# Attention heads processed in pairs: probability transposes and value products regrouped across Tensor, Scalar and Vector engines, with PSUM banks 5 to 7 reassigned

A Trainium2 kernel in raw Bass, reviewed for correctness before it was run.

## The reference

~~~python
import math
import jax, jax.numpy as jnp
from jax import lax
import numpy as np
D_MODEL = 1024
BATCH = 1
SEQ = 256
DEPTH = 1
N_Q_HEADS = 8
N_KV_HEADS = 4
GQA_GROUP = N_Q_HEADS // N_KV_HEADS
HEAD_DIM = 128
WINDOW = 128
BLOCK = 128
N_HALO = -(-WINDOW // BLOCK)
NEG_INF = -1e30
CONV_CH = D_MODEL
CONV_WIDTH = 31
CONV_PAD = (CONV_WIDTH - 1) // 2
CONV_IN_W = 2 * CONV_CH
Q_W = N_Q_HEADS * HEAD_DIM
KV_W = N_KV_HEADS * HEAD_DIM
GATE_W = 2 * D_MODEL
Q_OFF = CONV_IN_W
K_OFF = Q_OFF + Q_W
V_OFF = K_OFF + KV_W
G_OFF = V_OFF + KV_W
IN_WIDTH = G_OFF + GATE_W
N_GROUPS = 4
EXPERTS_PER_GROUP = 8
N_EXPERTS = N_GROUPS * EXPERTS_PER_GROUP
TOP_K = 2
EXPERT_HIDDEN = D_MODEL // 4
LN_EPS = 1e-5
DEEPNORM_ALPHA = (2.0 * DEPTH) ** 0.25
DEEPNORM_BETA = (8.0 * DEPTH) ** -0.25
kernel_name = "hybrid_conv_swa_hmoe_encoder"
def layer_norm(x, g, b):
    xf = x.astype(jnp.float32)
    mu = xf.mean(-1, keepdims=True)
    var = jnp.square(xf - mu).mean(-1, keepdims=True)
    return ((xf - mu) * lax.rsqrt(var + LN_EPS) * g + b).astype(x.dtype)
def conformer_conv(u, w_dw, b_dw, ln_g, ln_b, w_proj):
    a, gate = jnp.split(u, 2, axis=-1)
    h = a * jax.nn.sigmoid(gate)
    h = lax.conv_general_dilated(
        h, w_dw[:, None, :].astype(h.dtype), window_strides=(1,),
        padding=((CONV_PAD, CONV_PAD),),
        dimension_numbers=("NWC", "WIO", "NWC"),
        feature_group_count=CONV_CH) + b_dw
    h = jax.nn.silu(layer_norm(h, ln_g, ln_b))
    return h @ w_proj
def windowed_gqa(q, k, v, sink, slopes):
    B, S = q.shape[0], q.shape[1]
    nb = S // BLOCK
    span = (2 * N_HALO + 1) * BLOCK
    qb = q.reshape(B, nb, BLOCK, N_KV_HEADS, GQA_GROUP, HEAD_DIM)
    def band(t):
        tp = jnp.pad(t, ((0, 0), (N_HALO * BLOCK, N_HALO * BLOCK), (0, 0), (0, 0)))
        tp = tp.reshape(B, nb + 2 * N_HALO, BLOCK, N_KV_HEADS, HEAD_DIM)
        return jnp.concatenate([tp[:, o:o + nb] for o in range(2 * N_HALO + 1)], axis=2)
    kb, vb = band(k), band(v)
    s = jnp.einsum("bnqhgd,bnshd->bnhgqs", qb, kb,
                   preferred_element_type=jnp.float32) * (HEAD_DIM ** -0.5)
    qi = jnp.arange(BLOCK)[:, None]
    kj = jnp.arange(span)[None, :]
    rel = kj - N_HALO * BLOCK - qi
    kpos = jnp.arange(nb)[:, None, None] * BLOCK - N_HALO * BLOCK + kj
    valid = (jnp.abs(rel) <= WINDOW)[None] & (kpos >= 0) & (kpos < S)
    dist = jnp.abs(rel).astype(jnp.float32)
    alibi = -slopes.reshape(N_KV_HEADS, GQA_GROUP)[:, :, None, None] * dist
    s = jnp.where(valid[None, :, None, None], s + alibi, NEG_INF)
    sk = sink.astype(jnp.float32).reshape(N_KV_HEADS, GQA_GROUP)[:, :, None, None]
    m = jnp.maximum(s.max(-1, keepdims=True), sk)
    p = jnp.exp(s - m)
    p = p / (p.sum(-1, keepdims=True) + jnp.exp(sk - m))
    o = jnp.einsum("bnhgqs,bnshd->bnqhgd", p.astype(v.dtype), vb)
    return o.reshape(B, S, Q_W).astype(q.dtype)
def hierarchical_moe(x, w_rg, b_rg, w_re, b_re, w_gate_up, w_down):
    B, S, D = x.shape
    t = x.reshape(B * S, D)
    g_logits = (t @ w_rg + b_rg).astype(jnp.float32)
    g_prob = jax.nn.softmax(g_logits, axis=-1)
    g_idx = jnp.argmax(g_logits, axis=-1)
    g_w = jnp.take_along_axis(g_prob, g_idx[:, None], axis=-1)
    e_logits = (t @ w_re + b_re).astype(jnp.float32).reshape(-1, N_GROUPS, EXPERTS_PER_GROUP)
    e_in = jnp.take_along_axis(e_logits, g_idx[:, None, None], axis=1)[:, 0]
    e_prob = jax.nn.softmax(e_in, axis=-1)
    top_w, top_i = lax.top_k(e_prob, TOP_K)
    top_w = top_w / top_w.sum(-1, keepdims=True)
    expert_id = g_idx[:, None] * EXPERTS_PER_GROUP + top_i
    weight = g_w * top_w
    comb = (jax.nn.one_hot(expert_id, N_EXPERTS, dtype=jnp.float32) * weight[..., None]).sum(1)
    out = jnp.zeros((B * S, D), jnp.float32)
    for e in range(N_EXPERTS):
        hg, hu = jnp.split(t @ w_gate_up[e], 2, axis=-1)
        out = out + comb[:, e:e + 1] * ((jax.nn.silu(hg) * hu) @ w_down[e])
    return out.astype(x.dtype).reshape(B, S, D)
def setup_inputs(seed: int = 0) -> dict:
    key = jax.random.key(seed)
    ks = jax.random.split(key, 24)
    L, D = DEPTH, D_MODEL
    f32 = jnp.float32
    def nrm(k, shape, scale):
        return jax.random.normal(k, shape, f32) * scale
    x = nrm(ks[0], (BATCH, SEQ, D), 1.0)
    w_in = nrm(ks[1], (L, D, IN_WIDTH), D ** -0.5)
    w_in = w_in.at[:, :, V_OFF:V_OFF + KV_W].multiply(DEEPNORM_BETA)
    return {
        "x": x,
        "w_in": w_in,
        "b_gate": nrm(ks[2], (L, GATE_W), 0.02),
        "w_dw": nrm(ks[3], (L, CONV_WIDTH, CONV_CH), CONV_WIDTH ** -0.5),
        "b_dw": nrm(ks[4], (L, CONV_CH), 0.02),
        "conv_ln_g": 1.0 + nrm(ks[5], (L, CONV_CH), 0.02),
        "conv_ln_b": nrm(ks[6], (L, CONV_CH), 0.02),
        "w_conv_proj": nrm(ks[7], (L, CONV_CH, D), CONV_CH ** -0.5),
        "attn_sink": nrm(ks[8], (L, N_Q_HEADS), 0.5),
        "w_attn_proj": nrm(ks[9], (L, Q_W, D), Q_W ** -0.5),
        "w_out": nrm(ks[10], (L, D, D), D ** -0.5 * DEEPNORM_BETA),
        "ln1_g": 1.0 + nrm(ks[11], (L, D), 0.02),
        "ln1_b": nrm(ks[12], (L, D), 0.02),
        "w_router_group": nrm(ks[13], (L, D, N_GROUPS), D ** -0.5),
        "b_router_group": nrm(ks[14], (L, N_GROUPS), 0.01),
        "w_router_expert": nrm(ks[15], (L, D, N_EXPERTS), D ** -0.5),
        "b_router_expert": nrm(ks[16], (L, N_EXPERTS), 0.01),
        "w_gate_up": nrm(ks[17], (L, N_EXPERTS, D, 2 * EXPERT_HIDDEN), D ** -0.5),
        "w_down": nrm(ks[18], (L, N_EXPERTS, EXPERT_HIDDEN, D), EXPERT_HIDDEN ** -0.5 * DEEPNORM_BETA),
        "ln2_g": 1.0 + nrm(ks[19], (L, D), 0.02),
        "ln2_b": nrm(ks[20], (L, D), 0.02),
    }
def reference(x, w_in, b_gate, w_dw, b_dw, conv_ln_g, conv_ln_b, w_conv_proj, attn_sink,
              w_attn_proj, w_out, ln1_g, ln1_b, w_router_group, b_router_group,
              w_router_expert, b_router_expert, w_gate_up, w_down, ln2_g, ln2_b):
    B, S, _ = x.shape
    slopes = jnp.exp2(-8.0 * jnp.arange(1, N_Q_HEADS + 1, dtype=jnp.float32) / N_Q_HEADS)
    for l in range(DEPTH):
        proj = x @ w_in[l]
        conv_u = proj[..., :Q_OFF]
        q = proj[..., Q_OFF:K_OFF].reshape(B, S, N_Q_HEADS, HEAD_DIM)
        k = proj[..., K_OFF:V_OFF].reshape(B, S, N_KV_HEADS, HEAD_DIM)
        v = proj[..., V_OFF:G_OFF].reshape(B, S, N_KV_HEADS, HEAD_DIM)
        gates = jax.nn.sigmoid(proj[..., G_OFF:] + b_gate[l])
        g_conv, g_attn = gates[..., :D_MODEL], gates[..., D_MODEL:]
        conv_out = conformer_conv(conv_u, w_dw[l], b_dw[l], conv_ln_g[l], conv_ln_b[l], w_conv_proj[l])
        attn_out = windowed_gqa(q, k, v, attn_sink[l], slopes) @ w_attn_proj[l]
        mixed = (g_conv * conv_out + g_attn * attn_out) @ w_out[l]
        x = layer_norm(DEEPNORM_ALPHA * x + mixed, ln1_g[l], ln1_b[l])
        moe = hierarchical_moe(x, w_router_group[l], b_router_group[l], w_router_expert[l],
                               b_router_expert[l], w_gate_up[l], w_down[l])
        x = layer_norm(DEEPNORM_ALPHA * x + moe, ln2_g[l], ln2_b[l])
    return x
_drawn_inputs = setup_inputs
def setup_inputs(seed=0):
    import zlib
    import numpy as np
    out = dict(_drawn_inputs(seed))
    spreads = {}
    factors = {'b_gate': 8.0,
     'b_dw': 7.782,
     'conv_ln_g': 8.0,
     'conv_ln_b': 8.0,
     'attn_sink': 42.046,
     'b_router_group': 5.963,
     'b_router_expert': 17.347,
     'ln2_g': 8.122,
     'ln2_b': 8.38}
    for name, (base, spread) in spreads.items():
        noise = np.random.default_rng([zlib.crc32(name.encode()), seed]).standard_normal(out[name].shape)
        drawn = base * np.exp(spread * noise) if base else spread * noise
        out[name] = __import__('jax').numpy.asarray(drawn.astype(out[name].dtype))
    for name, factor in factors.items():
        out[name] = (out[name] * factor).astype(out[name].dtype)
    return out
~~~

## The kernel before

This version passed the check below.

Parts that the change does not touch are left out, as marked.

~~~python
from contextlib import ExitStack
import concourse.bass as bass
import numpy as np
from concourse import mybir
F32 = mybir.dt.float32
F32R = mybir.dt.float32r
I32 = mybir.dt.int32
ALU = mybir.AluOpType
ACT = mybir.ActivationFunctionType
X_AXIS = mybir.AxisListType.X
P = 128
D = 1024
SEQ = 256
HEADS, KV_HEADS = 8, 4
CONV_WIDTH = 31
PAD = (CONV_WIDTH - 1) // 2
WINDOW = 128
GROUPS, PER_GROUP = 4, 8
EXPERTS = GROUPS * PER_GROUP
HIDDEN = D // 4
LN_EPS = 1e-5
ALPHA = 2.0 ** 0.25
SCALE = float(P) ** -0.5
FAR = 3e32
NEVER = 1e30
NO_LOGIT = -8e30
KT = D // P
TT = SEQ // P
HT = HIDDEN // P
LOGITS = GROUPS + EXPERTS
HALF_ROWS = P // 2
NEEDLES = 8
HALF = 512
ORDER = [c for i in range(KT) for c in (i, KT + i)]
ORDER += list(range(16, 32)) + list(range(40, 48)) + list(range(32, 40))
N_IN = len(ORDER)
B_ATTN, B_CONV, B_OUT = N_IN, N_IN + KT, N_IN + 2 * KT
N_BLOCKS = N_IN + 3 * KT
Q_BLOCK, V_BLOCK, GATE_BLOCK = 16, 28, 32
WARM_START, WARM_ROUTE, WARM_PLACE, WARM_END = 3, 7, 1, 5
RAW = 4
SPLIT = 2
PSUM_PAIRS = 3
DVE_TAPS = KT * CONV_WIDTH
def taps_in(b):
    if b < 20:
        return 6 + (b + 1) % 2
    if b < 30:
        return 7
    if b < 34:
        return 0
    return 4 if b == 34 else 10 if b < 39 else 8
B_MEAN, B_VAR = 44, B_ATTN
B_SILU = 52
B_NORM = 36
OVER_FREE = 61
NATIVE = (0, 1)
def split_block(n):
    return [b for b in range(N_BLOCKS) if b not in NATIVE][n]
def splits_before(b):
    return b - sum(n < b for n in NATIVE)
WIN = 64
PAIRS = EXPERTS // 2
WINDOWS = SEQ // WIN
ROUTED = 2 * SEQ
SLOTS = 4
GU_N = KT * 2 * HIDDEN
GU_HALF = GU_N // 2
WD_N = HT * D
SLOT_N = GU_N + WD_N
EXTRA, GU_HOMES = SLOTS, SLOTS + 2
LATE, FIRST, WD_HOMES = SLOTS, SLOTS + 2, SLOTS + 4
RING = 3
# ... lines 74 to 83 left out
C_IDENT, C_TRI, C_IOTA = 0, P, 2 * P
C_RANK4 = C_IOTA + ROUTED
C_TOKEN = C_RANK4 + GROUPS
C_END = C_TOKEN + TT
A_BGATE = 0
A_WDW = 16
A_BDW = A_WDW + KT * CONV_WIDTH
A_LNG = A_BDW + KT
A_LNB = A_LNG + KT
A_LN1 = A_LNB + KT
A_END = A_LN1 + 2 * KT
R_BIAS, R_SINK, R_END = 0, LOGITS, LOGITS + HEADS
# ... lines 96 to 107 left out
def encoder_kernel(nc, first, x, consts, dists, chan, rows, w_in, w_attn, w_conv, w_out, ln1, ln2, w_router,
                   w_gate_up, w_down, out):
    with ExitStack() as ctx:
        def sb(name, shape, dt=F32):
            return ctx.enter_context(nc.sbuf_tensor(name, shape, dt))
        def sem(name):
            return ctx.enter_context(nc.semaphore(name))
# ... lines 115 to 124 left out
        pT_at = nc.sbuf_base
        pT = sb("pT", [P, 2, TT, SEQ])
        sig_at = nc.sbuf_base
        sig = sb("sig", [P, 2, SEQ])
# ... lines 129 to 132 left out
        a_at = nc.sbuf_base
        a_hi, a_lo = sb("a_hi", [P, KT, SEQ], F32R), sb("a_lo", [P, KT, SEQ], F32R)
        w_hi = sb("w_hi", [P, SPLIT, D], F32R)
        w_lo_at = nc.sbuf_base
# ... lines 137 to 139 left out
        eps = sb("eps", [P, 1])
        small = sb("small", [P, 8, 2 * HEADS])
        stat = sb("stat", [P, TT, 2, 6])
        mv = sb("mv", [P, TT, 5])
# ... lines 144 to 159 left out
        acc = carve(KT * SEQ).rearrange("p (i t) -> p i t", i=KT)
        qT = carve(HEADS * SEQ).rearrange("p (i t) -> p i t", i=HEADS)
        v_sb = carve(TT * KV_HEADS * P).rearrange("p (t n) -> p t n", t=TT)
        prob = carve(HEADS * TT * SEQ).rearrange("p (h t n) -> p h t n", h=HEADS, t=TT)
        dist = carve(TT * SEQ)
        assert at[0] <= 2 * SLOT_N
# ... lines 166 to 210 left out
        gat = [gat_sb[:, i, :, :] for i in range(2)]
        swished, h_sb = pT[:, 1, 0, :], pT[:, 1, 1, :]
        warm = pT[:, 0, 0, :]
        hT = kT[:, 0, :].rearrange("p (k n) -> p k n", k=HT)
        std_diagonal = sig[:, 0, P:2 * P]
        tri_r, ones_r, onehot = sums_sb[:, 0, :], sums_sb[:, 1, :], onehot_sb[:]
        info = [info_sb[:, i, :, :] for i in range(2)]
        info_parts = [info_sb[:, i, :, 1:5].rearrange("p t (j n) -> p t j n", n=2) for i in range(2)]
        weight_hi, weight_lo = weight_sb[:, 0, :, :], weight_sb[:, 1, :, :]
        token = [kT[:, 1, 32 + i:33 + i] for i in range(2)]
        weight = [kT[:, 1, 34 + i:35 + i] for i in range(2)]
        both_parts = kT[:, 1, 36:38]
        more_place = kT[:, 1, 40:40 + 2 * TT].rearrange("p (t j) -> p t j", t=TT)
        ident = con[:, C_IDENT:C_IDENT + P]
        tri = con[:, C_TRI:C_TRI + P]
        iota = con[:, C_IOTA:C_IOTA + ROUTED]
        rank4 = con[:, C_RANK4:C_RANK4 + GROUPS]
        bank = [ctx.enter_context(nc.psum_tensor(f"bank{i}", [P, HALF], F32)) for i in range(8)]
        pair_bank = bank[0:3]
        score_bank = bank[6:8]
        t_bank, o_bank = bank[5], [bank[6], bank[7]]
        tap_bank, rstd_bank = bank[3], bank[7]
        mean_bank, var_bank, total_bank = bank[4][:, 0:SEQ], bank[4][:, SEQ:2 * SEQ], bank[4][:].rearrange(
            "p (a t) -> p a t", a=2)
        square_bank = bank[3][:].rearrange("p (a t) -> p a t", a=2)
        out_bank = [bank[3], bank[4], bank[5], bank[6]]
        first_choice = choice_sb[:]
        first_bank = [bank[1], bank[2], bank[3], bank[6]]
        part_bank = [bank[7][:, 384:512], bank[1][:, 0:P]]
        logit_bank = bank[7][:, 0:TT * LOGITS].rearrange("p (t n) -> p t n", t=TT)
        lg = bank[7][:, P:P + TT * LOGITS].rearrange("p (t n) -> p t n", t=TT)
        group_key = rg[:, 2, :, :]
        largest = bank[7][:, 224:224 + TT * NEEDLES].rearrange("p (t n) -> p t n", t=TT)
        first_place = bank[7][:, 240:240 + TT * 4].rearrange("p (t n) -> p t n", t=TT)
        marked = bank[7][:, 256:256 + TT * (EXPERTS + NEEDLES)].rearrange("p (t n) -> p t n", t=TT)
        wr_bank = bank[5][:, 0:2 * LOGITS].rearrange("p (a n) -> p a n", a=2)
        turned_bank = [bank[0], bank[1], bank[2], bank[3]]
        y_bank, turn_bank = [bank[1], bank[2]], bank[7]
        s_first = [sem(f"s_first{k}") for k in range(KT)]
# ... lines 250 to 264 left out
        denominators_done = sem("denominators_done")
        scores_done, scores_read = sem("scores_done"), sem("scores_read")
        neg_max_done, exp_done, sink_in, sink_exp = (
            sem(n) for n in ("neg_max_done", "exp_done", "sink_in", "sink_exp"))
        prob_ready, p_turned, p_copied = sem("prob_ready"), sem("p_turned"), sem("p_copied")
        pv_done, o_hi_done, o_lo_done = sem("pv_done"), sem("o_hi_done"), sem("o_lo_done")
        attn_gated, conv_gated, merged = sem("attn_gated"), sem("conv_gated"), sem("merged")
        m_hi_done, m_lo_done = sem("m_hi_done"), sem("m_lo_done")
# ... lines 273 to 343 left out
        def _(sp):
# ... lines 345 to 359 left out
            for b in range(3, N_BLOCKS):
# ... lines 361 to 381 left out
                if b == OVER_FREE:
                    sp.wait_ge(silu_done, KT)
                    sp.wait_ge(c_lo_done, KT)
                    sp.wait_ge(pv_done, HEADS)
                if OVER_FREE <= b < OVER_FREE + 8 and (b - OVER_FREE) % 2 == 0:
                    load_half(2 + (b - OVER_FREE) // 4, (b - OVER_FREE) // 2 % 2)
# ... lines 388 to 494 left out
        def _(act):
            def split_hi(b, halves=(0, 1)):
                n = splits_before(b)
                for h in halves:
# ... lines 499 to 505 left out
                    elif n >= SPLIT:
                        act.wait_ge(block_done, split_block(n - SPLIT) + 1)
                    nc.scalar.copy(w_hi[:, n % SPLIT, m], raw[:, raw_of(b), m]).then_inc(w_hi_done, 1)
            def evacuate(q):
                src = pair_bank[q % PSUM_PAIRS]
# ... lines 511 to 515 left out
                elif V_BLOCK // 2 <= q < GATE_BLOCK // 2:
                    act.wait_ge(block_done, GATE_BLOCK)
                    nc.scalar.copy(v_sb[:, q - V_BLOCK // 2, :], src[:]).then_inc(qkv_copied, 1)
                elif q < GATE_BLOCK // 2:
                    n = 2 * (q - Q_BLOCK // 2)
                    dst = qT[:, n:n + 2, :] if n < HEADS else kT[:, n - 8:n - 6, :]
                    nc.scalar.copy(dst, src[:].rearrange("p (a t) -> p a t", a=2)).then_inc(qkv_copied, 1)
                elif q < N_IN // 2:
                    if q == GATE_BLOCK // 2:
# ... lines 525 to 531 left out
                elif q >= B_CONV // 2:
                    m = q - B_CONV // 2
                    act.wait_ge(merged, m + 1)
                    nc.scalar.copy(a_hi[:, 2 * m:2 * m + 2, :], gates[:, 2 * m:2 * m + 2, :]).then_inc(m_hi_done, 1)
            def exponentials(h):
                act.wait_ge(neg_max_done, h // 2 + 1)
                for t in range(TT):
                    ins = nc.scalar.activation(prob[:, h, t, :], prob[:, h, t, :], ACT.Exp, scale=SCALE,
                                               bias=small[:, 1, TT * h + t:TT * h + t + 1],
                                               accum_out=small[:, 2, TT * h + t:TT * h + t + 1])
                ins.then_inc(exp_done, 1)
            def normalize(h):
                for t in range(TT):
                    ins = nc.scalar.mul(prob[:, h, t, :], prob[:, h, t, :], small[:, 7, TT * h + t:TT * h + t + 1])
                ins.then_inc(prob_ready, 1)
            def copy_pT(h):
                act.wait_ge(p_turned, h + 1)
                if h >= 2:
                    act.wait_ge(pv_done, h - 1)
                nc.scalar.copy(pT[:, h % 2, :, :], t_bank[:].rearrange("p (a t) -> p a t", a=2)).then_inc(p_copied, 1)
            def split_o(h):
                act.wait_ge(pv_done, h + 1)
                nc.scalar.copy(a_hi[:, h, :], o_bank[h % 2][:, 0:SEQ]).then_inc(o_hi_done, 1)
            def conv_silu(tiles):
                act.wait_ge(x_lo_done, KT)
                act.wait_ge(block_done, N_IN)
                for i in tiles:
                    act.wait_ge(scaled, i // 2 + 1)
                    g, c = par[:, A_LNG + i:A_LNG + i + 1], par[:, A_LNB + i:A_LNB + i + 1]
                    nc.scalar.activation(x_hi[:, i, :], acc[:, i, :], ACT.Silu, scale=g, bias=c)
                    nc.scalar.activation(acc[:, i, :], acc[:, i, :], ACT.Silu, scale=g, bias=c).then_inc(silu_done, 1)
            act.wait_ge(warm_set, 1)
            nc.scalar.activation(sig[:, 0, 0:1], warm[:, 0:1], ACT.Sigmoid).then_inc(table_loaded, 1)
            act.wait_ge(table_loaded, 1)
            for k in range(KT):
                act.wait_ge(s_first[k], 16)
                nc.scalar.copy(x_hi[:, k, :], xT_raw[:, k, :]).then_inc(x_hi_done, 1)
                if k in (5, 7):
                    split_hi(2, ((k - 5) // 2,))
            for b in range(3, N_BLOCKS):
                if b != B_NORM:
                    split_hi(b)
                if 32 <= b <= 35:
                    for h in (2 * (b - 32), 2 * (b - 32) + 1):
                        exponentials(h)
                        if b == 35:
                            split_hi(B_NORM, (h % 2,))
                    if b == 35:
                        act.wait_ge(sink_in, 1)
                        nc.scalar.activation(small[:, 4, :], small[:, 3, :], ACT.Exp).then_inc(sink_exp, 1)
                if b % 2 and b >= 3:
                    q = (b - 3) // 2
                    if q < B_OUT // 2 and q != V_BLOCK // 2:
                        if q == V_BLOCK // 2 + 1:
                            evacuate(q - 1)
                        evacuate(q)
                if b == B_NORM:
                    act.wait_ge(denominators_done, 1)
                if B_NORM <= b < B_NORM + HEADS:
                    normalize(b - B_NORM)
                if 39 <= b < 39 + HEADS:
                    copy_pT(b - 39)
                if 40 <= b < 40 + HEADS:
                    split_o(b - 40)
                if b == B_VAR:
                    for m in range(0, KT, 2):
                        act.wait_ge(centered, m // 2 + 1)
                        nc.scalar.activation(square[:, m:m + 2, :], acc[:, m:m + 2, :],
                                             ACT.Square).then_inc(squared, 1)
                if b == B_VAR + 3:
                    act.wait_ge(var_done, 1)
                    act.wait_ge(consts_set, 4)
                    nc.scalar.activation(sig[:, 0, :], var_bank, ACT.Sqrt, bias=eps[:, 0:1]).then_inc(std_done, 1)
                    nc.scalar.activation(mv[:, 0, 3:4], eps[:, 0:1], ACT.Silu)
                if B_SILU <= b < B_SILU + KT // 2:
                    conv_silu(range(2 * (b - B_SILU), 2 * (b - B_SILU) + 2))
            def deviation(t, norms=0):
                act.wait_ge(ln_var, norms + t + 1)
                nc.scalar.activation(mv[:, t, 2:3], mv[:, t, 1:2], ACT.Sqrt, bias=eps[:, 0:1]).then_inc(ln_std, 1)
            def copy_r(n, t, c):
                act.wait_ge(out_done, n + 1)
                nc.scalar.copy(xt[:, t, c * HALF:(c + 1) * HALF], out_bank[2 * t + c][:]).then_inc(r_copied, 1)
            def copy_rT(n, t, c):
                act.wait_ge(r_turned, n + 1)
                nc.scalar.copy(x1T[:, 4 * c:4 * c + 4, t * P:(t + 1) * P],
                               turned_bank[n][:].rearrange("p (a t) -> p a t", a=4)).then_inc(rT_by_act, 1)
            def normalize_rows(t, c):
# ... lines 619 to 621 left out
            def split_x1(t, c):
                m = slice(c * HALF, (c + 1) * HALF)
                nc.scalar.copy(x1_hi[:, t, m], xt[:, t, m]).then_inc(x1_hi_done, 1)
            nc.scalar.activation(sig[:, 0, 0:1], eps[:, 0:1], ACT.Sqrt)
            for n, (t, c) in enumerate(((0, 0), (1, 0), (0, 1), (1, 1))):
# ... lines 627 to 643 left out
            def copy_info(p, u):
                act.wait_ge(info_done, p + 1)
                if from_pair(p, 2):
                    act.wait_ge(h_ready, p - 1)
                    act.wait_ge(scatter_built, p - 1)
                nc.scalar.copy(token[u], info_out(p)[:, 0:1])
                for j in range(2):
                    rows_j = slice(j * WIN, (j + 1) * WIN)
# ... lines 652 to 659 left out
            def copy_hT(p):
                act.wait_ge(h_turned, p + 1)
                if from_pair(p, 1):
                    act.wait_ge(down_done, 2 * p)
                nc.scalar.copy(hT, turn_bank[:, 0:HT * P].rearrange("p (k n) -> p k n", k=HT)).then_inc(hT_copied, 1)
            def split_y_hi(p):
                for c in range(2):
# ... lines 667 to 669 left out
                    whole = is_pair(p, PAIRS - 1) and c == 1
                    nc.scalar.copy(y_last if whole else y_hi[:, c * HALF:(c + 1) * HALF],
                                   y_bank[c][:]).then_inc(y_hi_done, 1)
            def copy_sorted():
# ... lines 674 to 730 left out
        def _(dve):
# ... lines 732 to 799 left out
            def evacuate(q):
# ... lines 801 to 813 left out
                elif q >= B_CONV // 2:
# ... lines 815 to 822 left out
                    dve.wait_ge(m_hi_done, m + 1)
                    nc.vector.tensor_tensor(a_lo[:, 2 * m:2 * m + 2, :], g,
                                            a_hi[:, 2 * m:2 * m + 2, :].bitcast(F32),
                                            ALU.subtract).then_inc(m_lo_done, 1)
            def take_scores(h):
                dve.wait_ge(scores_done, h + 1)
                slope = 2.0 ** (-8.0 * (h + 1) / HEADS)
                nc.vector.scalar_tensor_tensor(prob[:, h, :, :].rearrange("p t n -> p (t n)"), dist, -slope / SCALE,
                                               score_bank[h % 2][:], ALU.mult, ALU.add).then_inc(scores_read, 1)
                if h % 2:
                    dve.wait_ge(scores_read, h + 1)
                    n = TT * (h - 1)
                    chained(nc.vector.tensor_reduce(small[:, 0, n:n + 4],
                                                    prob[:, h - 1:h + 1, :, :].rearrange("p h t n -> p (h t) n"),
                                                    X_AXIS, ALU.max))
                    nc.vector.scalar_tensor_tensor(
                        small[:, 1, n:n + 4].rearrange("p (h t) -> p h t", h=2),
                        small[:, 0, n:n + 4].rearrange("p (h t) -> p h t", h=2), -SCALE,
                        small[:, 5, h - 1:h + 1].unsqueeze(2).broadcast_to([P, 2, TT]),
                        ALU.mult, ALU.min).then_inc(neg_max_done, 1)
            def sinks():
                dve.wait_ge(neg_max_done, HEADS // 2)
                nc.vector.tensor_tensor(small[:, 3, :].rearrange("p (h t) -> p h t", h=HEADS),
                                        small[:, 1, :].rearrange("p (h t) -> p h t", h=HEADS),
                                        row[:, R_SINK:R_SINK + HEADS].unsqueeze(2).broadcast_to([P, HEADS, TT]),
                                        ALU.add).then_inc(sink_in, 1)
            def denominators():
                dve.wait_ge(exp_done, HEADS)
                dve.wait_ge(sink_exp, 1)
                chained(nc.vector.tensor_tensor(small[:, 6, :], small[:, 2, :], small[:, 4, :], ALU.add))
                nc.vector.reciprocal(small[:, 7, :], small[:, 6, :]).then_inc(denominators_done, 1)
            def split_o(h):
                dve.wait_ge(o_hi_done, h + 1)
                nc.vector.tensor_tensor(a_lo[:, h, :], o_bank[h % 2][:, 0:SEQ], a_hi[:, h, :].bitcast(F32),
                                        ALU.subtract).then_inc(o_lo_done, 1)
            for k in range(KT):
                dve.wait_ge(x_hi_done, k + 1)
                nc.vector.tensor_tensor(x_lo[:, k, :], xT_raw[:, k, :], x_hi[:, k, :].bitcast(F32),
                                        ALU.subtract).then_inc(x_lo_done, 1)
            for b in range(N_BLOCKS):
                if b == 2:
                    dve.wait_ge(consts_set, 4)
                if b == 6:
                    dve.wait_ge(s_par, 16)
                    dve.wait_ge(s_con, 16)
                if b == 28:
                    dve.wait_ge(s_row, 16)
                    dve.wait_ge(s_dist, 16)
                    chained(nc.vector.tensor_scalar(small[:, 5, 0:HEADS], row[:, R_SINK:R_SINK + HEADS], -1.0, None,
                                                    ALU.mult))
                if b % 2 and b >= 3 and (b - 3) // 2 < B_OUT // 2:
                    evacuate((b - 3) // 2)
                if 30 <= b <= 33:
                    take_scores(2 * (b - 30))
                    take_scores(2 * (b - 30) + 1)
                    if b == 33:
                        sinks()
                if b == 36:
                    denominators()
                if 40 <= b < 40 + HEADS:
                    split_o(b - 40)
                if b <= B_MEAN:
                    some_taps(taps_in(b) if b < B_MEAN else DVE_TAPS, (b - 5) // 2 + 1 if b >= 5 else 0)
                    sum_tiles()
                if b == B_MEAN + 2:
                    center()
                if b == B_VAR + 1:
                    dve.wait_ge(s_wr, 16)
                    per_channel = [par[:, A_LN1 + n * KT:A_LN1 + (n + 1) * KT].unsqueeze(2).broadcast_to([P, KT, LOGITS])
                                   for n in range(2)]
                    chained(nc.vector.tensor_tensor(bias_wr, wr, per_channel[1], ALU.mult))
                    chained(nc.vector.tensor_tensor(wr, wr, per_channel[0], ALU.mult))
                    for a, w in enumerate((wr, bias_wr)):
                        ins = nc.vector.tensor_reduce(wr_sums[:, a, :], w.rearrange("p k n -> p n k"), X_AXIS, ALU.add)
                    ins.then_inc(wr_summed, 1)
                if b == B_CONV - 2:
                    dve.wait_ge(wr_means_done, 1)
                    nc.vector.tensor_tensor(wr, wr, wr_bank[:, 0, :].unsqueeze(1).broadcast_to([P, KT, LOGITS]),
                                            ALU.subtract)
# ... lines 902 to 923 left out
                if b in (B_OUT - 5, B_OUT - 3):
# ... lines 925 to 928 left out
                    for c in range(2):
                        nc.vector.tensor_scalar(out_bank[2 * t + c][:], xt[:, t, c * HALF:(c + 1) * HALF], ALPHA, None,
                                                ALU.mult).then_inc(residual_set, 1)
            def moments(t, c, values):
                ins = nc.vector.bn_stats(stat[:, t, c, :], values)
                if c:
                    chained(ins)
# ... lines 936 to 1136 left out
            nc.vector.scalar_tensor_tensor(xt[:, 0, HALF:], r, mv[:, 0, 3:4], ln2_rows[:, 1, HALF:], ALU.mult,
                                           ALU.add).then_inc(result, 1)
        @block.tensor
        def _(pe):
            mm = nc.tensor.matmul
            def three_products(dst, pairs, first, last, **kw):
                (ah, al), (bh, bl) = pairs
                mm(dst, ah, bh, start=first, stop=False, **kw)
                mm(dst, ah, bl, start=False, stop=False, **kw)
                return mm(dst, al, bh, start=False, stop=last, **kw)
            def column_block(b, hi, lo, tile_ready=None):
                q = b // 2
# ... lines 1149 to 1163 left out
            def native_blocks():
                for k in range(KT):
                    pe.wait_ge(s_first[k], 16)
                    for b in NATIVE:
                        ins = mm(pair_bank[0][:, b * SEQ:(b + 1) * SEQ], native_w[:, k, b * P:(b + 1) * P],
                                 xT_raw[:, k, :], start=(k == 0 and b == 0), stop=(k == KT - 1), skip_group_check=True)
                ins.then_inc(block_done, len(NATIVE))
# ... lines 1171 to 1180 left out
                        tokens = slice(t * P, (t + 1) * P)
                        ins = three_products(pair_bank[(V_BLOCK // 2 + t) % PSUM_PAIRS][:],
                                             ((x_hi[:, k, tokens], x_lo[:, k, tokens]),
                                              (w_hi[:, n % SPLIT, m], w_lo[:, n % SPLIT, m])), k == 0, k == KT - 1)
                    if a == 0:
                        ins.then_inc(half_done, 1)
                ins.then_inc(block_done, 1)
            def scores(h):
                if h == 0:
                    pe.wait_ge(qkv_copied, (V_BLOCK - Q_BLOCK) // 2)
                if h >= 2:
                    pe.wait_ge(scores_read, h - 1)
                for t in range(TT):
                    ins = mm(score_bank[h % 2][:, t * SEQ:(t + 1) * SEQ], qT[:, h, t * P:(t + 1) * P],
                             kT[:, h // 2, :], start=True, stop=True)
                ins.then_inc(scores_done, 1)
            def turn_p(h):
                pe.wait_ge(prob_ready, h + 1)
                if h >= 1:
                    pe.wait_ge(p_copied, h)
                for kb in range(TT):
                    for t in range(TT):
                        ins = nc.tensor.transpose(t_bank[:, kb * SEQ + t * P:kb * SEQ + (t + 1) * P],
                                                  prob[:, h, t, kb * P:(kb + 1) * P], ident)
                ins.then_inc(p_turned, 1)
            def values(h):
                pe.wait_ge(p_copied, h + 1)
                if h == 0:
                    pe.wait_ge(qkv_copied, (GATE_BLOCK - Q_BLOCK) // 2)
                    pe.wait_ge(scores_read, HEADS)
                if h >= 2:
                    pe.wait_ge(o_lo_done, h - 1)
                for kb in range(TT):
                    ins = mm(o_bank[h % 2][:, 0:SEQ], v_sb[:, kb, (h // 2) * P:(h // 2 + 1) * P],
                             pT[:, h % 2, kb, :], start=(kb == 0), stop=(kb == TT - 1))
                ins.then_inc(pv_done, 1)
            def keep_warm(dst, count, unread=warm):
                for _ in range(count):
                    mm(dst, ones[:], unread, start=True, stop=True)
            def average(dst, done, first):
                for a in range(2):
                    ins = mm(dst, mean_ones[:], sig[:, a, :], start=(first and a == 0), stop=(a == 1),
                             skip_group_check=True)
                ins.then_inc(done, 1)
            pe.wait_ge(warm_set, 1)
            keep_warm(bank[7][:, 0:SEQ], WARM_START)
            for c in range(2):
                mm(bank[3][:, c * SEQ:(c + 1) * SEQ], ones[:], warm, start=(c == 0), stop=True, skip_group_check=True)
            native_blocks()
            for b in range(len(NATIVE), N_IN):
                if b == len(NATIVE):
                    pe.wait_ge(x_lo_done, KT)
                if b == 24:
                    pe.wait_ge(s_con, 16)
                if V_BLOCK <= b < GATE_BLOCK:
                    value_block(b)
                else:
                    column_block(b, x_hi, x_lo)
                if 29 <= b <= 32:
                    scores(2 * (b - 29))
                    scores(2 * (b - 29) + 1)
                if 37 <= b < 37 + HEADS:
                    turn_p(b - 37)
                if 38 <= b < 38 + HEADS:
                    values(b - 38)
                if b == B_MEAN:
                    pe.wait_ge(summed, 1)
                    average(mean_bank, mean_done, True)
            for b in range(B_ATTN, B_CONV):
                column_block(b, a_hi, a_lo, o_lo_done if b == B_ATTN else None)
                if b == B_VAR:
                    pe.wait_ge(squares_summed, 1)
                    average(var_bank, var_done, False)
                if b == B_VAR + 3:
                    pe.wait_ge(p_copied, HEADS)
                    pe.wait_ge(wr_summed, 1)
                    mm(wr_bank[:, 0, :], mean_ones[:], wr_sums[:, 0, :], start=True, stop=True)
                    mm(wr_bank[:, 1, :], ones[:], wr_sums[:, 1, :], start=True, stop=True).then_inc(wr_means_done, 1)
            pe.wait_ge(wr_ready, 1)
            for n in (2, 3):
                ins = mm(out_bank[n][:], a_hi[:, 0, 0:P], a_hi[:, 0:2, :], start=True, stop=True)
            ins.then_inc(written, 1)
            for b in range(B_CONV, B_OUT):
                column_block(b, x_hi, x_lo, c_lo_done if b == B_CONV else None)
            pe.wait_ge(residual_set, 2 * TT)
            for b in range(B_OUT, N_BLOCKS):
# ... lines 1267 to 1269 left out
                for c in range(2):
                    pe.wait_ge(w_lo_done, 2 * s + c + 1)
                    for t in range(TT):
                        n = slice(c * HALF, (c + 1) * HALF)
                        m = slice(t * P, (t + 1) * P)
                        ins = three_products(out_bank[2 * t + c][:], ((a_hi[:, k, m], a_lo[:, k, m]),
                                             (w_hi[:, s % SPLIT, n], w_lo[:, s % SPLIT, n])), False, k == KT - 1,
                                             skip_group_check=True)
# ... lines 1278 to 1283 left out
            def turn_r(n, t, c):
                pe.wait_ge(r_copied, n + 1)
                for i in range(4):
                    at = 4 * c + i
                    ins = nc.tensor.transpose(turned_bank[n][:, i * P:(i + 1) * P], xt[:, t, at * P:(at + 1) * P], ident)
                ins.then_inc(r_turned, 1)
            def logit_parts(t, c):
                for k in range(4 * c, 4 * c + 4):
                    rows_j = slice(k % 2 * HALF_ROWS, (k % 2 + 1) * HALF_ROWS)
                    ins = mm(part_bank[t][rows_j, :], wr_sb[:, k * LOGITS:k * LOGITS + HALF_ROWS],
                             x1T[:, k, t * P:(t + 1) * P], start=(k < 2), stop=(k >= KT - 2))
                if c:
                    ins.then_inc(parts_done, 1)
            def logits(t):
                pe.wait_ge(parts_copied, t + 1)
                return mm(logit_bank[:, t, :], parts[t], both_halves, start=True, stop=True)
            turn_r(0, 0, 0)
            turn_r(1, 1, 0)
# ... lines 1302 to 1318 left out
            pe.wait_ge(onehot_done, 1)
            mm(bank[4][:, 0:TT * EXPERTS], tri_r, onehot.rearrange("p t n -> p (t n)"), start=True, stop=False,
               skip_group_check=True)
            mm(bank[4][:, EXPERTS:TT * EXPERTS], ones_r, onehot[:, 0, :], start=False, stop=True,
               skip_group_check=True).then_inc(ranks_done, 1)
            mm(bank[5][:, 0:EXPERTS], ones_r, onehot[:, 0, :], start=True, stop=False)
            mm(bank[5][:, 0:EXPERTS], ones_r, onehot[:, 1, :], start=False, stop=True).then_inc(ranks_done, 1)
            keep_warm(bank[2][:, 0:SEQ], WARM_PLACE, iota[:, 0:SEQ])
            def gather_first():
                for t in range(TT):
                    pe.wait_ge(x1_lo_done, 2 * t + 2)
                    pe.wait_ge(first_built, t + 1)
                    for k in range(KT):
                        n = slice(k * P, (k + 1) * P)
                        dst = first_bank[k // 2][:, (k % 2) * SEQ:(k % 2 + 1) * SEQ]
                        mm(dst, x1_hi[:, t, n], first_places[:, t, :], start=(t == 0 and k % 2 == 0), stop=False,
                           skip_group_check=True)
                        ins = mm(dst, x1_lo[:, t, n], first_places[:, t, :], start=False, stop=(t == TT - 1),
                                 skip_group_check=True)
                        if t == TT - 1 and k % 2:
                            ins.then_inc(first_gathered, 1)
            def gather_sorted():
                pe.wait_ge(compact_built, TT)
                pe.wait_ge(h_ready, 2)
                for k in range(KT):
# ... lines 1344 to 1346 left out
                    for t in range(TT):
                        mm(out_bank[k % 4][:], x1_hi[:, t, n], compact[:, t, :], start=(t == 0), stop=False)
                        ins = mm(out_bank[k % 4][:], x1_lo[:, t, n], compact[:, t, :], start=False,
                                 stop=(t == TT - 1))
                    ins.then_inc(gathered, 1)
            def slot_info(p, u):
                pe.wait_ge(gat_built, p + 1)
                for t in range(TT):
                    ins = mm(info_out(p), gat[u][:, t, :], info[u][:, t, :], start=(t == 0), stop=(t == TT - 1))
                ins.then_inc(info_done, 1)
            def products(p, u, weights):
# ... lines 1358 to 1362 left out
                for k in range(KT):
# ... lines 1364 to 1366 left out
                    for j in range(2):
                        ins = mm(gu_bank(p)[j * WIN:(j + 1) * WIN, :], xg[u][:, k, j * WIN:(j + 1) * WIN],
                                 weights(j, k // (KT // 2), k % (KT // 2) == 0)[:, n], start=(k == 0), stop=(k == KT - 1))
                    if k == KT // 2 - 1:
# ... lines 1371 to 1383 left out
            def turn_h(p):
                pe.wait_ge(h_ready, p + 1)
                pe.wait_ge(info_copied, 2 if is_pair(p, 0) else p + 1)
                for k in range(HT):
                    ins = nc.tensor.transpose(turn_bank[:, k * P:(k + 1) * P], h_sb[:, k * P:(k + 1) * P], ident)
                ins.then_inc(h_turned, 1)
            def down(p, weights):
                for c in range(2):
# ... lines 1392 to 1395 left out
                    for k in range(HT):
                        for j in range(2):
                            ins = mm(y_bank[c][j * WIN:(j + 1) * WIN, :], hT[:, k, j * WIN:(j + 1) * WIN],
                                     by_row(weights(j))[:, k, n], start=(k == 0), stop=(k == HT - 1))
                    ins.then_inc(down_done, 1)
            def scatter(p, u, c):
# ... lines 1402 to 1410 left out
                for t in range(TT):
# ... lines 1412 to 1414 left out
                    if whole:
                        ins = mm(dst, s.bitcast(F32), y_last, start=False, stop=True, skip_group_check=True)
                        ins.then_inc(scattered if t == TT - 1 else last_done, 1)
                        continue
                    mm(dst, s, y_hi[:, n], start=False, stop=False, skip_group_check=True)
                    ins = mm(dst, s, y_lo[:, n], start=False, stop=True, skip_group_check=True)
                    if c and t == TT - 1:
                        ins.then_inc(scattered, 1)
# ... lines 1423 to 1471 left out
            for c in range(2):
                pe.wait_ge(centred_rows, c + 1)
                mm(out_bank[2 + c][:], std_diagonal, ln2_rows[:, 1, c * HALF:(c + 1) * HALF], start=False, stop=True,
                   skip_group_check=True).then_inc(offset_added, 1)
def kernel(x, w_in, b_gate, w_dw, b_dw, conv_ln_g, conv_ln_b, w_conv_proj, attn_sink, w_attn_proj, w_out,
# ... lines 1477 to 1518 left out
    for name, a in arrays.items():
        sent[f"in_{name}"] = np.ascontiguousarray(a)
        args.append(nc.dram_tensor(f"in_{name}", a.shape, F32, kind="ExternalInput").ap())
    out = nc.dram_tensor("out_x", (SEQ, D), F32, kind="ExternalOutput").ap()
# ... lines 1523 to 1526 left out
~~~

## The change

The change handles attention heads two at a time, on every second weight block from 38 to 46, so that the engines hand work over less often. Each visit of the Tensor engine multiplies the previous pair by V and then transposes the next pair. Transposes get two banks (5 and 7), so a pair no longer waits for its own first copy. The two value products share bank 6, one 256-column half per head of the pair.

~~~diff
--- before.py
+++ after.py
@@ -50,8 +50,9 @@
     if b < 34:
         return 0
     return 4 if b == 34 else 10 if b < 39 else 8
 B_MEAN, B_VAR = 44, B_ATTN
+HEAD_BLOCKS = range(38, 38 + HEADS + 1, 2)
 B_SILU = 52
 B_NORM = 36
 OVER_FREE = 61
 NATIVE = (0, 1)
@@ -227,9 +228,9 @@
         rank4 = con[:, C_RANK4:C_RANK4 + GROUPS]
         bank = [ctx.enter_context(nc.psum_tensor(f"bank{i}", [P, HALF], F32)) for i in range(8)]
         pair_bank = bank[0:3]
         score_bank = bank[6:8]
-        t_bank, o_bank = bank[5], [bank[6], bank[7]]
+        t_bank, o_bank = [bank[5], bank[7]], [bank[6][:, h * SEQ:(h + 1) * SEQ] for h in range(2)]
         tap_bank, rstd_bank = bank[3], bank[7]
         mean_bank, var_bank, total_bank = bank[4][:, 0:SEQ], bank[4][:, SEQ:2 * SEQ], bank[4][:].rearrange(
             "p (a t) -> p a t", a=2)
         square_bank = bank[3][:].rearrange("p (a t) -> p a t", a=2)
@@ -547,12 +548,12 @@
             def copy_pT(h):
                 act.wait_ge(p_turned, h + 1)
                 if h >= 2:
                     act.wait_ge(pv_done, h - 1)
-                nc.scalar.copy(pT[:, h % 2, :, :], t_bank[:].rearrange("p (a t) -> p a t", a=2)).then_inc(p_copied, 1)
+                nc.scalar.copy(pT[:, h % 2, :, :], t_bank[h % 2][:].rearrange("p (a t) -> p a t", a=2)).then_inc(p_copied, 1)
             def split_o(h):
                 act.wait_ge(pv_done, h + 1)
-                nc.scalar.copy(a_hi[:, h, :], o_bank[h % 2][:, 0:SEQ]).then_inc(o_hi_done, 1)
+                nc.scalar.copy(a_hi[:, h, :], o_bank[h % 2]).then_inc(o_hi_done, 1)
             def conv_silu(tiles):
                 act.wait_ge(x_lo_done, KT)
                 act.wait_ge(block_done, N_IN)
                 for i in tiles:
@@ -588,12 +589,16 @@
                 if b == B_NORM:
                     act.wait_ge(denominators_done, 1)
                 if B_NORM <= b < B_NORM + HEADS:
                     normalize(b - B_NORM)
-                if 39 <= b < 39 + HEADS:
-                    copy_pT(b - 39)
-                if 40 <= b < 40 + HEADS:
-                    split_o(b - 40)
+                if b - 2 in HEAD_BLOCKS:
+                    n = b - 2 - HEAD_BLOCKS[0]
+                    for h in (n - 2, n - 1):
+                        if h >= 0:
+                            split_o(h)
+                    for h in (n, n + 1):
+                        if h < HEADS:
+                            copy_pT(h)
                 if b == B_VAR:
                     for m in range(0, KT, 2):
                         act.wait_ge(centered, m // 2 + 1)
                         nc.scalar.activation(square[:, m:m + 2, :], acc[:, m:m + 2, :],
@@ -852,9 +857,9 @@
                 chained(nc.vector.tensor_tensor(small[:, 6, :], small[:, 2, :], small[:, 4, :], ALU.add))
                 nc.vector.reciprocal(small[:, 7, :], small[:, 6, :]).then_inc(denominators_done, 1)
             def split_o(h):
                 dve.wait_ge(o_hi_done, h + 1)
-                nc.vector.tensor_tensor(a_lo[:, h, :], o_bank[h % 2][:, 0:SEQ], a_hi[:, h, :].bitcast(F32),
+                nc.vector.tensor_tensor(a_lo[:, h, :], o_bank[h % 2], a_hi[:, h, :].bitcast(F32),
                                         ALU.subtract).then_inc(o_lo_done, 1)
             for k in range(KT):
                 dve.wait_ge(x_hi_done, k + 1)
                 nc.vector.tensor_tensor(x_lo[:, k, :], xT_raw[:, k, :], x_hi[:, k, :].bitcast(F32),
@@ -878,10 +883,11 @@
                     if b == 33:
                         sinks()
                 if b == 36:
                     denominators()
-                if 40 <= b < 40 + HEADS:
-                    split_o(b - 40)
+                if b - 4 in HEAD_BLOCKS[:-1]:
+                    for h in (b - 4 - HEAD_BLOCKS[0], b - 3 - HEAD_BLOCKS[0]):
+                        split_o(h)
                 if b <= B_MEAN:
                     some_taps(taps_in(b) if b < B_MEAN else DVE_TAPS, (b - 5) // 2 + 1 if b >= 5 else 0)
                     sum_tiles()
                 if b == B_MEAN + 2:
@@ -1195,13 +1201,15 @@
                              kT[:, h // 2, :], start=True, stop=True)
                 ins.then_inc(scores_done, 1)
             def turn_p(h):
                 pe.wait_ge(prob_ready, h + 1)
-                if h >= 1:
-                    pe.wait_ge(p_copied, h)
+                if h == 1:
+                    pe.wait_ge(scores_read, HEADS)
+                if h >= 2:
+                    pe.wait_ge(p_copied, h - 1)
                 for kb in range(TT):
                     for t in range(TT):
-                        ins = nc.tensor.transpose(t_bank[:, kb * SEQ + t * P:kb * SEQ + (t + 1) * P],
+                        ins = nc.tensor.transpose(t_bank[h % 2][:, kb * SEQ + t * P:kb * SEQ + (t + 1) * P],
                                                   prob[:, h, t, kb * P:(kb + 1) * P], ident)
                 ins.then_inc(p_turned, 1)
             def values(h):
                 pe.wait_ge(p_copied, h + 1)
@@ -1210,9 +1218,9 @@
                     pe.wait_ge(scores_read, HEADS)
                 if h >= 2:
                     pe.wait_ge(o_lo_done, h - 1)
                 for kb in range(TT):
-                    ins = mm(o_bank[h % 2][:, 0:SEQ], v_sb[:, kb, (h // 2) * P:(h // 2 + 1) * P],
+                    ins = mm(o_bank[h % 2], v_sb[:, kb, (h // 2) * P:(h // 2 + 1) * P],
                              pT[:, h % 2, kb, :], start=(kb == 0), stop=(kb == TT - 1))
                 ins.then_inc(pv_done, 1)
             def keep_warm(dst, count, unread=warm):
                 for _ in range(count):
@@ -1238,12 +1246,16 @@
                     column_block(b, x_hi, x_lo)
                 if 29 <= b <= 32:
                     scores(2 * (b - 29))
                     scores(2 * (b - 29) + 1)
-                if 37 <= b < 37 + HEADS:
-                    turn_p(b - 37)
-                if 38 <= b < 38 + HEADS:
-                    values(b - 38)
+                if b in HEAD_BLOCKS:
+                    n = b - HEAD_BLOCKS[0]
+                    for h in (n - 2, n - 1):
+                        if h >= 0:
+                            values(h)
+                    for h in (n, n + 1):
+                        if h < HEADS:
+                            turn_p(h)
                 if b == B_MEAN:
                     pe.wait_ge(summed, 1)
                     average(mean_bank, mean_done, True)
             for b in range(B_ATTN, B_CONV):
~~~

## The check

The check is the build for the chip, then a run in the instruction-level simulator with its race detector on. The run must end, and the outputs must be finite and agree with the reference within bounds. The ways it can end:

A. it passes
B. a data race: two accesses to the same memory (SBUF, PSUM or DRAM) that nothing orders, a PSUM bank conflict among them
C. a semaphore race: a wait that different increments can meet, or an increment or clear that is not ordered with a wait and can change what the wait sees
D. deadlock or hang: instructions wait on each other for ever, whether the build finds the cycle, the simulator stops, or the run times out
E. NaN or inf turns up in an output or on the way
F. wrong values: finite, but they differ from the reference by more than the check allows
G. a read of memory that was never written or still holds another tile's data, or an access out of bounds
H. the build refuses the kernel: no space, an operand or instruction that the hardware rules do not allow, or a check of the builder such as low-precision accumulation
I. the chip stops the program with an error

## The review, before the run

**Schedule and counts.** `HEAD_BLOCKS` is 38, 40, 42, 44, 46.
- PE runs `turn_p` 0..7 at b=38..44 and `values` 0..7 at b=40..46, inside `range(len(NATIVE), N_IN)` with N_IN=48.
- ACT runs `copy_pT` at 40..46 and `split_o` at 42..48.
- DVE runs `split_o` at 42, 44, 46, 48.
- Each head occurs exactly once per engine, so `p_turned`, `p_copied`, `pv_done`, `o_hi_done` and `o_lo_done` all reach 8.

**Deadlock.** `values(2)` at PE 42 needs `p_copied` 3, which ACT 42 supplies, and `o_lo_done` 1, which DVE 42 supplies. Those need `pv_done` from PE 40 and `p_turned` 3 from PE 40, and `turn_p(2)` there needs only `p_copied` 1 from ACT 40. ACT runs `split_hi(b)` before its head work, so the column blocks are fed. `normalize(7)` at ACT 43 precedes `turn_p(7)` at PE 44. On DVE, `split_o` comes before `center()` at 46. No cycle found.

**t_bank (5 and 7).** `turn_p(1)` is the first new writer of bank 7 and waits for `scores_read` 8, which covers the last score read. For h≥2, `pe.wait_ge(p_copied, h - 1)` covers the copy of head h-2, which used the same bank. Later use of bank 7 as `rstd_bank` follows DVE's wait on `o_hi_done` 8, and ACT issues that increment after `copy_pT(7)`. Safe.

**pT.** `copy_pT(h)` waits for `pv_done` h-1, so `values(h-2)` has finished reading. Safe.

**Accumulation bits in bank 6.** `values(1)` starts with `start=True`, which clears bits for the whole bank but not the data. `values(0)` has closed by then, so its half stays valid. `scores` already does this in one bank. Values are correct.

**Bank 6 as o_bank: the least trusted place.** Before, heads 0 and 1 lay in banks 6 and 7. ACT could therefore read one while PE filled the other. Now both lie in `bank[6][:, h * SEQ:(h + 1) * SEQ]`, on all 128 partitions, but the waits are still per half:
- ACT `split_o(0)` waits only `act.wait_ge(pv_done, h + 1)`, that is 1. PE goes straight on to `values(1)`, writing columns 256:512 of the same bank. Its waits are `p_copied` 2 (an earlier ACT copy) and, since h<2, no `o_lo_done`.
- The earlier ACT wait at b=42 is block 40 done, and PE signals that before `values(0)`. It does not help.
- DVE `split_o(0)` needs only `o_hi_done` 1, so it too is unordered with `values(1)`.
- The next pair has a second hole. `values(2)` waits for `o_lo_done` 1, but DVE's `split_o(1)` (increment 2) may still be reading bank 6. `p_copied` 3 orders only ACT's `split_o(1)` before it.
- The pattern repeats for pairs 2/3, 4/5 and 6/7.

The Trainium skill's page "PSUM — Partial Sum Buffer" says two engines on one bank and 32-partition quadrant collide even at disjoint columns, and that guards must go by bank. The rest of the kernel seems to follow this. `gather_first` signals only after both halves of a bank (`k % 2`), and `part_bank` is split over banks 7 and 1.

The repair is for `split_o` of either head to wait until the whole pair's `pv_done` is in. The first `values` of the next pair must also wait for both `o_lo_done` increments of the pair before.

**Shapes and numerics.** `o_bank[h % 2]` is already a [128, 256] slice, and its uses drop the old indexing. Dtypes and arithmetic are unchanged. No new uninitialised read appears.

The remaining doubt is whether the detector compares PSUM by bank or by bytes. By bytes the halves are disjoint and the version would pass.

A 0.17, B 0.75, C 0.01, D 0.03, E 0.01, F 0.01, G 0.01, H 0.01, I 0.00
Forecast: B.

## The result

The version failed with a data race.

~~~text
PsumBankConflict: PSUM bank conflict (core 0): Activation READ(bank6) and the earlier PE WRITE(bank6) both use PSUM bank 6, partitions 0-31, and nothing orders them: the earlier instruction is PE instruction #937 and engine Activation is only synchronized with PE instructions through #935. Two engines may not access one 2048-byte PSUM bank within the same 32-partition quadrant at the same time, reads included and whether or not their bytes overlap (here partitions 0-127 on PE and 0-127 on Activation): the bank is one single-ported RAM per partition and the hardware does not arbitrate. On trn2 the NEFF runs to completion and NRT reports TRAINIUM_NC_ERROR_TYPE_PSUM_COLLISION (NRT_EXEC_COMPLETED_WITH_ERR, code 1004), a colliding read can return corrupted data and a colliding Activation or DVE write is mostly dropped; measured for every pairing of a PE write, an Activation read or write and a DVE read or write in one block, clean across quadrants and across banks. Order the two with a semaphore wait, or put them on different banks. (neuron-cc's scheduler fences such pairs, in a pass concourse does not run; Tile serializes the accesses to each PSUM bank.)
Prior Instruction I-4144 :  PE Matmult out=[dt.float32@bank6_set+256:[[512, 128], [1, 256]]] in=[dt.float32@pT_set+768:[[1024, 128], [1, 256]], dt.float32@slots_set+19184:[[24576, 128], [1, 128]]] start_tensor_calc=False stop_tensor_calc=True tile_size=(128, 128) tile_position=(0, 0)  update:S[pv_done]++1
Current Instruction I-1241 : ACT TensorCopy wait:S[pv_done]>=1 out=[dt.float32r@a_hi_set:[[2048, 128], [1, 256]]] in=[dt.float32@bank6_set:[[512, 128], [1, 256]]]  update:S[o_hi_done]++1
~~~

## The repair

A later version passed the same check. Against the failing version:

~~~diff
--- before.py
+++ after.py
@@ -545,19 +545,19 @@
                 for t in range(TT):
                     ins = nc.scalar.mul(prob[:, h, t, :], prob[:, h, t, :], small[:, 7, TT * h + t:TT * h + t + 1])
                 ins.then_inc(prob_ready, 1)
             def copy_pT(h):
                 act.wait_ge(p_turned, h + 1)
                 if h >= 2:
                     act.wait_ge(pv_done, h - 1)
                 nc.scalar.copy(pT[:, h % 2, :, :], t_bank[h % 2][:].rearrange("p (a t) -> p a t", a=2)).then_inc(p_copied, 1)
             def split_o(h):
-                act.wait_ge(pv_done, h + 1)
+                act.wait_ge(pv_done, h // 2 * 2 + 2)
                 nc.scalar.copy(a_hi[:, h, :], o_bank[h % 2]).then_inc(o_hi_done, 1)
             def conv_silu(tiles):
                 act.wait_ge(x_lo_done, KT)
                 act.wait_ge(block_done, N_IN)
                 for i in tiles:
                     act.wait_ge(scaled, i // 2 + 1)
                     g, c = par[:, A_LNG + i:A_LNG + i + 1], par[:, A_LNB + i:A_LNB + i + 1]
                     nc.scalar.activation(x_hi[:, i, :], acc[:, i, :], ACT.Silu, scale=g, bias=c)
                     nc.scalar.activation(acc[:, i, :], acc[:, i, :], ACT.Silu, scale=g, bias=c).then_inc(silu_done, 1)
@@ -851,19 +851,19 @@
                                         small[:, 1, :].rearrange("p (h t) -> p h t", h=HEADS),
                                         row[:, R_SINK:R_SINK + HEADS].unsqueeze(2).broadcast_to([P, HEADS, TT]),
                                         ALU.add).then_inc(sink_in, 1)
             def denominators():
                 dve.wait_ge(exp_done, HEADS)
                 dve.wait_ge(sink_exp, 1)
                 chained(nc.vector.tensor_tensor(small[:, 6, :], small[:, 2, :], small[:, 4, :], ALU.add))
                 nc.vector.reciprocal(small[:, 7, :], small[:, 6, :]).then_inc(denominators_done, 1)
             def split_o(h):
-                dve.wait_ge(o_hi_done, h + 1)
+                dve.wait_ge(o_hi_done, h // 2 * 2 + 2)
                 nc.vector.tensor_tensor(a_lo[:, h, :], o_bank[h % 2], a_hi[:, h, :].bitcast(F32),
                                         ALU.subtract).then_inc(o_lo_done, 1)
             for k in range(KT):
                 dve.wait_ge(x_hi_done, k + 1)
                 nc.vector.tensor_tensor(x_lo[:, k, :], xT_raw[:, k, :], x_hi[:, k, :].bitcast(F32),
                                         ALU.subtract).then_inc(x_lo_done, 1)
             for b in range(N_BLOCKS):
                 if b == 2:
                     dve.wait_ge(consts_set, 4)
@@ -1211,19 +1211,19 @@
                         ins = nc.tensor.transpose(t_bank[h % 2][:, kb * SEQ + t * P:kb * SEQ + (t + 1) * P],
                                                   prob[:, h, t, kb * P:(kb + 1) * P], ident)
                 ins.then_inc(p_turned, 1)
             def values(h):
                 pe.wait_ge(p_copied, h + 1)
                 if h == 0:
                     pe.wait_ge(qkv_copied, (GATE_BLOCK - Q_BLOCK) // 2)
                     pe.wait_ge(scores_read, HEADS)
                 if h >= 2:
-                    pe.wait_ge(o_lo_done, h - 1)
+                    pe.wait_ge(o_lo_done, h // 2 * 2)
                 for kb in range(TT):
                     ins = mm(o_bank[h % 2], v_sb[:, kb, (h // 2) * P:(h // 2 + 1) * P],
                              pT[:, h % 2, kb, :], start=(kb == 0), stop=(kb == TT - 1))
                 ins.then_inc(pv_done, 1)
             def keep_warm(dst, count, unread=warm):
                 for _ in range(count):
                     mm(dst, ones[:], unread, start=True, stop=True)
             def average(dst, done, first):
                 for a in range(2):
~~~

## Which parts matter

Each of these was run through the same check:

- only the part of the repair at lines 554 to 554 (from `act.wait_ge(pv_done, h + 1)`) of the failing version: failed with a data race ("PsumBankConflict: PSUM bank conflict (core 0): DVE READ(bank6) and the earlier Activation READ(bank6) both use PSUM bank 6, partitions 0-31, and nothing orders them: the earlier instruction is Activation instruction #150 and engine DVE is only synchronized with Activation instructions through #149. Two engines may not access one 2048-byte PSUM bank within the same 32-partition quadrant at the same time, reads included and whether or not their bytes overlap (here partitions 0-127 on Activation and 0-127 on DVE): the bank is one single-ported RAM per parti")
- only the part of the repair at lines 860 to 860 (from `dve.wait_ge(o_hi_done, h + 1)`) of the failing version: failed with a data race, as before
- only the part of the repair at lines 1220 to 1220 (from `pe.wait_ge(o_lo_done, h - 1)`) of the failing version: failed with a data race, as before
- the repair without its part at lines 554 to 554 (from `act.wait_ge(pv_done, h + 1)`) of the failing version: failed with a data race, as before
- the repair without its part at lines 860 to 860 (from `dve.wait_ge(o_hi_done, h + 1)`) of the failing version: failed with a data race ("PsumBankConflict: PSUM bank conflict (core 0): DVE READ(bank6) and the earlier Activation READ(bank6) both use PSUM bank 6, partitions 0-31, and nothing orders them: the earlier instruction is Activation instruction #150 and engine DVE is only synchronized with Activation instructions through #149. Two engines may not access one 2048-byte PSUM bank within the same 32-partition quadrant at the same time, reads included and whether or not their bytes overlap (here partitions 0-127 on Activation and 0-127 on DVE): the bank is one single-ported RAM per parti")
- the repair without its part at lines 1220 to 1220 (from `pe.wait_ge(o_lo_done, h - 1)`) of the failing version: failed with a data race ("PsumBankConflict: PSUM bank conflict (core 0): PE WRITE(bank6) and the earlier DVE READ(bank6) both use PSUM bank 6, partitions 0-31, and nothing orders them: the earlier instruction is DVE instruction #262 and engine PE is only synchronized with DVE instructions through #261. Two engines may not access one 2048-byte PSUM bank within the same 32-partition quadrant at the same time, reads included and whether or not their bytes overlap (here partitions 0-127 on DVE and 0-127 on PE): the bank is one single-ported RAM per partition and the hardware does not")

## Why

**The fault.** The change moves both heads of a pair into one PSUM bank:

`o_bank` becomes `[bank[6][:, h * SEQ:(h + 1) * SEQ] for h in range(2)]`.

Even heads take columns 0:256 and odd heads take columns 256:512, on all 128 partitions. Before, even heads lay in bank 6 and odd heads in bank 7. Three per-head waits were right for that layout and were kept:

- ACT: `act.wait_ge(pv_done, h + 1)`
- DVE: `dve.wait_ge(o_hi_done, h + 1)`
- PE: `pe.wait_ge(o_lo_done, h - 1)`

**How the message arises.** The Activation instruction waits for `S[pv_done]>=1`. In `split_o` that is h + 1 = 1, so it is `split_o(0)`, reading `bank6_set` from column 0. The first `pv_done` increment sits on the second matmul of `values(0)`.

PE then issues the two matmuls of `values(1)`. The prior instruction is the second of them:

- It writes `bank6_set+256`.
- It reads `pT_set+768`, which is 512·1 + 256, so slot 1 and kb = 1.
- It is two instructions past #935.

Before it PE waits for `p_copied` 2, which ACT raised before `split_o(0)` in its own order. For h < 2 there is no `o_lo_done` wait. Nothing therefore orders that write against the ACT read. The columns are disjoint, but the checker compares by bank and quadrant.

**The repair.** All three lines are needed; no smaller subset among those run passed.

- `act.wait_ge(pv_done, h // 2 * 2 + 2)` gives 2, 2, 4, 4, 6, 6, 8, 8. ACT reads only after both writes of the pair. Alone, or left out, the check still fails.
- `dve.wait_ge(o_hi_done, h // 2 * 2 + 2)` makes DVE wait for both ACT reads. Without it the tool reports a DVE read against an earlier Activation read. This fits DVE `split_o(0)` after `o_hi_done` 1, beside ACT `split_o(1)`.
- `pe.wait_ge(o_lo_done, h // 2 * 2)` gives 2, 2, 4, 4, 6, 6 for h = 2..7. Without it the tool reports a PE write against an earlier DVE read. This fits `values(2)` after `o_lo_done` 1, while DVE `split_o(1)` still reads.

Together they make bank 6 cycle in four ordered steps: PE writes both halves, ACT reads both, DVE reads both, PE writes the next pair. This is a cure, because it adds real semaphore order and leaves no pair of engines in the bank at once. It closes no cycle: the repaired version ran to its end, and the reads that `values(2)` now waits for are reads of what PE wrote in its visit at b = 40.

**What did not have to change.** The repair leaves `HEAD_BLOCKS`, the two-bank `t_bank`, the new `turn_p` waits and `copy_pT` as they were, and that version passed.

**Not settled.** Each printed message names one conflict, so the later races in the original failing version are not shown. DVE `split_o(0)` against `values(1)` is also unordered by reading the code, but no run shows it on its own. Giving each head a bank of its own again while keeping the pairing was not run.

## On a chip

Yes, where the accesses overlap in time: the Trainium skill's page "PSUM — Partial Sum Buffer" gives measurements of two engines in one bank and quadrant, disjoint columns and read against read included, ending with status 1004 and colliding reads mostly returning wrong data. Here that could put wrong values into `a_hi` or `a_lo` and so into the attention output. This kernel was not run on a chip, so how often the accesses would meet is not shown.

## The review in hindsight

The review was right, and the deciding step was to set the new `o_bank` line against waits that had not changed: "Now both lie in `bank[6][:, h * SEQ:(h + 1) * SEQ]`, on all 128 partitions, but the waits are still per half". It named the pair the tool reported, `split_o(0)` on ACT against `values(1)` on PE. It also found the second hole, `values(2)` against DVE's `split_o(1)`, which the run without line 1220 bears out.

There is one real flaw. For DVE it checked only the PE write: "DVE `split_o(0)` needs only `o_hi_done` 1, so it too is unordered with `values(1)`." It did not ask whether ACT's next read, `split_o(1)`, overlaps DVE's first, though the rule it cited covers two readers.

Its proposed repair therefore asks for the pair's `pv_done` and both `o_lo_done` increments, but never for both `o_hi_done` increments. The run without line 860 failed on a DVE read against an earlier Activation read of bank 6, which fits that pair. The line `dve.wait_ge(o_hi_done, h + 1)` shows it: after one increment ACT is free to start its second read of bank 6.

## What to carry to other kernels

When a change packs two buffers into one PSUM bank on the same 32-partition quadrants, every semaphore that guarded them separately between two engines must be counted again for the bank as a whole, since disjoint columns give no protection between engines. List every engine that touches the bank and check each pair of engines, two readers included. Here three engines took turns and each of the three handovers needed its own wait for the whole pair; each of the partial repairs that was run still failed.
